# A change to a kernel

A Trainium2 kernel in raw Bass. Each change is traced through the code before it is run; then its result is given, and at the end why.

## The inputs

From the reference program:

~~~python
D_MODEL = 1024
BATCH = 1
SEQ = 256
DEPTH = 1
HEAD_DIM = 64
SWA_HEADS = 8
SWA_KV_HEADS = 2
SWA_WINDOW = 128
SWA_BLOCK = 128
RNN_WIDTH = D_MODEL
RNN_BLOCKS = 16
RNN_BLOCK_WIDTH = RNN_WIDTH // RNN_BLOCKS
RNN_CONV = 4
RGLRU_C = 8.0
MOBA_HEADS = 8
MOBA_BLOCK = 256
MOBA_TOPK = 3
NUM_BUCKETS = 32
MAX_DISTANCE = 2048
D_FF = 2816
FFN_CONV = 3
RMS_EPS = 1e-6
NEG_INF = -1e30
N_BRANCH = 3
SWA_Q = SWA_HEADS * HEAD_DIM
SWA_KV = SWA_KV_HEADS * HEAD_DIM
MOBA_W = MOBA_HEADS * HEAD_DIM
IN_WIDTHS = (SWA_Q, SWA_KV, SWA_KV, RNN_WIDTH, RNN_WIDTH, MOBA_W, MOBA_W, MOBA_W, N_BRANCH * D_MODEL)
IN_OFFSETS = tuple(sum(IN_WIDTHS[:i + 1]) for i in range(len(IN_WIDTHS) - 1))
D_IN = sum(IN_WIDTHS)
D_MIX = SWA_Q + RNN_WIDTH + MOBA_W
DEPTH_2 = 2
CHUNK = 64
MEM_LEN = 256
HEAD_GROUP = 64
A_WIDTH = 384
B_WIDTH = 320
C_WIDTH = 320
MIX_WIDTH = A_WIDTH + B_WIDTH + C_WIDTH
N_MIX_GROUPS = MIX_WIDTH // HEAD_GROUP
C_GROUPS = C_WIDTH // HEAD_GROUP
A_KERNEL = 31
X_HEADS = 4
def setup_inputs(seed=0):
    out = dict(first_inputs(seed))
    for name, value in second_inputs(seed + 1).items():
        if name != "x":
            out[name + "_2"] = value
    return out
def setup_inputs(seed=0):
    import zlib
    import numpy as np
    out = dict(_drawn_inputs(seed))
    spreads = {}
    factors = {'norm_mix': 2.819,
     'qnorm_a': 4.773,
     'knorm_a': 8.0,
     'sinks': 5.302,
     'rnn_conv_b': 4.051,
     'rnn_gate_a_b': 8.0,
     'rnn_gate_x_b': 8.0,
     'qnorm_c': 6.119,
     'knorm_c': 8.0,
     'ffn_conv_b': 4.348,
     'ln_a_g_2': 3.002,
     'ln_a_b_2': 3.082,
     'ln_c_g_2': 3.085,
     'ln_c_b_2': 4.079,
     'norm_x_g_2': 7.356,
     'norm_mem_g_2': 4.947,
     'norm_final_g_2': 8.449,
     'norm_ffn_g_2': 3.677}
    for name, (base, spread) in spreads.items():
        noise = np.random.default_rng([zlib.crc32(name.encode()), seed]).standard_normal(out[name].shape)
        drawn = base * np.exp(spread * noise) if base else spread * noise
        out[name] = __import__('jax').numpy.asarray(drawn.astype(out[name].dtype))
    for name, factor in factors.items():
        out[name] = (out[name] * factor).astype(out[name].dtype)
    return out
~~~

## The kernel

This version passes the check below. Parts that the changes do not touch are left out, as marked.

~~~python
from contextlib import ExitStack
import numpy as np
import concourse.bass as bass
from concourse import mybir
ALU = mybir.AluOpType
ACT = mybir.ActivationFunctionType
F32 = mybir.dt.float32
F32R = mybir.dt.float32r
U32 = mybir.dt.uint32
I32 = mybir.dt.int32
AX_X = mybir.AxisListType.X
P = 128
T = 256
TB = T // P
D = 1024
DC = D // P
# ... lines 17 to 23 left out
NE = 8
# ... lines 25 to 28 left out
RAW = 6
# ... lines 30 to 67 left out
def plan(w):
# ... lines 69 to 103 left out
    for j in range(4):
        for b in range(3):
            dense("g", w_in, [(GL + b * D + j * 256, 256)], "act")
# ... lines 107 to 115 left out
    for l in range(2):
# ... lines 117 to 128 left out
        for j in range(4):
            dense(f"xv{l}", w["w_xkv_2"][l], [(D + j * 256, 256)], "dve")
# ... lines 131 to 143 left out
def build_program(nc, w, onehot, out, bias_dram):
# ... lines 145 to 166 left out
                plain_no[n] = len(plain_no)
            else:
                split_no[n] = len(split_no)
            total[n % RAW] += 16 * len(parts)
            landed_at[n] = total[n % RAW]
            size_of[n] = 256 * max(p[1] + p[2] for p in parts)
            n += 1
    n_split = len(split_no)
    mod_slots = [first_slot[g] for m in ("mod1", "mod2", "mod3") for g in stage_groups[m]]
    ctx = ExitStack()
    with ctx:
        def sb(name, shape, dt=F32):
            return ctx.enter_context(nc.sbuf_tensor(name, shape, dt))
        sems = {}
        def sem(name):
            if name not in sems:
                sems[name] = ctx.enter_context(nc.semaphore(name))
            return sems[name]
        raw = sb("raw", [P, RAW, SLOT])
        whi = sb("whi", [P, SPLIT, SLOT], F32R)
        wlo = sb("wlo", [P, SPLIT, SLOT], F32R)
# ... lines 188 to 193 stand in the diff
        arena = sb("arena", [P, 5888])
        vec = sb("vec", [P, N_VEC])
        mod = sb("mod", [P, 48])
        gain = sb("gain", [P, DC])
        coef = sb("coef", [P, DC])
        tiny = sb("tiny", [P, 8, DC])
        cact = sb("cact", [P, DC])
        rt = sb("rt", [P, T])
        ident = sb("ident", [P, P])
        ones = sb("ones", [P, P])
        hsel = sb("hsel", [P, 162])
        spread = sb("spread", [P, 512])
        sinks = sb("sinks", [P, 8])
        consts = sb("consts", [P, 4])
        small = sb("small", [P, 2, 8])
        pair = ctx.enter_context(nc.psum_tensor("pair", [P, PAIRS, 2, 512], F32))
        misc = ctx.enter_context(nc.psum_tensor("misc", [P, 4, 512], F32))
        banks = pair[:, :, :, :].rearrange("p a b c -> p (a b) c")
        flag = sb("flag", [1, 1], I32)
        rw = sb("rw", [P, DC, NE])
        logit = sb("logit", [P, TB, NE])
        best = sb("best", [P, TB, 8])
        besti = sb("besti", [P, TB, 8], U32)
        topw = sb("topw", [P, TB, 4])
# ... lines 218 to 223 stand in the diff
            v = arena[:, at:at + size]
            if len(shape) == 1:
                return v
            names = "abc"[:len(shape)]
            return v.rearrange(f"p ({' '.join(names)}) -> p {' '.join(names)}",
                               **{k: s for k, s in zip(names, shape)})
        stage_rows = aview(0, NV, P)
        start_sq = aview(3072, DC, T)
        oh = arena[0:32, 2048:2048 + T]
        relb = arena[0:32, 2400:2400 + NHEAD]
        brow = arena[0:NHEAD, 2560:2560 + 512]
        x_tok = work[:, :, :].rearrange("p a b -> p (a b)").rearrange("p (i d) -> p i d", i=TB)
        qa, ka, qc, kc = aview(0, 4, T), aview(1024, 2, T), aview(1536, 4, T), aview(2560, 4, T)
        va, vc = aview(3584, TB, 128), aview(3840, TB, 512)
        qk = aview(0, 14, T)
        qk_sq = aview(4864, 2, 2, T)
        s_buf = [work[:, 0:2, :].rearrange("p a b -> p (a b)")[:, 0:384],
                 work[:, 2:4, :].rearrange("p a b -> p (a b)")[:, 0:384]]
        pt_buf = [work[:, 4:6, :].rearrange("p a b -> p (a b)")[:, 0:384],
                  aview(4864, 384)]
        bias_buf = [work[:, 6, :].rearrange("p (a b) -> p a b", a=2), work[:, 7, :].rearrange("p (a b) -> p a b", a=2)]
# ... lines 245 to 247 left out
        xrp, yg = aview(0, DC, T + 3), aview(2080, DC, T)
        gw = aview(4128, 2, DC, HD)
        xc = aview(5152, 2, T)
        wmul = [aview(4128, 4, T), banks[:, 0:2, :].rearrange("p a (c t) -> p (a c) t", t=T)]
        tmp2 = aview(5152, 2, T)
        g_sig = aview(0, 2, 6, T)
        mrg = aview(3072, 2, 2, T)
        mrg2 = aview(4096, 2, 2, T)
        acc = aview(0, 3, 2, T)
        sg = aview(1536, 3, T)
        uf = aview(2304, 3, T)
        y8 = aview(0, DC, T)
        yap = aview(2048, 3, T + 30)
        cg = aview(2048 + 858, 3, T)
        prod = aview(2048 + 858 + 768, 3, T + 2)
        vb = aview(2048 + 858 + 768 + 774, 3, T)
        sgm = aview(5216, 2, T)
        vcb = cg
        wflat = work[:, :, :].rearrange("p a b -> p (a b)")
        vtok = wflat[:, 0:768].rearrange("p (i f) -> p i f", i=TB)
        wst = wflat[:, 768:768 + 640].rearrange("p (g j) -> p g j", g=5)
        wsl = wflat[:, 1408:1408 + 640].rearrange("p (g j) -> p g j", g=5)
        gb = aview(5216, 3, P)
        sq3 = cg
        m_tok = work[:, :, :].rearrange("p a b -> p (a b)").rearrange("p (i d) -> p i d", i=TB)
        m_sq = oph[:, 0:8, :].rearrange("p a b -> p (a b)").rearrange("p (i d) -> p i d", i=TB)
        queries, keys_at = [b[:, 0:8, :] for b in (oph, opl)], [b[:, 8:16, :] for b in (oph, opl)]
        values_at = [b[:, 16:24, :].rearrange("p a b -> p (a b)").rearrange("p (i d) -> p i d", i=TB) for b in (oph, opl)]
# ... lines 276 to 287 stand in the diff
        tri = rt[:, 0:P]
        def x_bank(l, h):
            return pair[:, 1 - pair_seq[stage_groups[f"xo{l}"][0]] % PAIRS, h % 2, :]
        def exps(h):
            return 3 * (h + 1) if h < 8 else 24 + 2 * (h - 7)
        def gate_last(j):
            return 1 if j == 0 else 6 * j - 1
        @block.sync
        def _(sp):
            def vector_loads():
                sp.wait_ge(sem("rows_cleared"), 1)
                for name, rows in VEC:
                    r = VROW[name]
                    if name in DOUBLED:
                        for half in (0, 64):
                            sp.dma_start(stage_rows[r % P:r % P + 1, r // P, half:half + 64], w[name])\
                                .then_inc(sem("vec_landed"), 16)
                        continue
                    if name in PIECEWISE:
                        per = rows // 3
                        src = w[name] if len(w[name].shape) == 2 else w[name].rearrange("l k c -> (l k) c")
# ... lines 309 to 316 left out
                    dims = "abc"[:len(flat.shape) - 1]
                    if len(flat.shape) == 1:
                        flat = flat.rearrange("(r p) -> r p", p=P)
                    elif len(flat.shape) == 2:
# ... lines 321 to 332 left out
                sp.dma_start(sinks[:], bass.AP(w["sinks"].tensor, 0, [[0, P], [1, 8]])).then_inc(sem("table_landed"), 16)
# ... lines 334 to 337 left out
            for _, slots, _ in groups:
                for parts, _ in slots:
# ... lines 340 to 345 left out
                    dst = raw[:, n % RAW, :].rearrange("p (c m) -> p c m", m=256)
                    for src, c0, nc_, col, width, at_ in parts:
                        sp.dma_start(dst[:, c0:c0 + nc_, at_:at_ + width],
# ... lines 349 to 352 left out
            def source(e, k):
# ... lines 354 to 359 left out
                return wd[e, row:row + 256, :].rearrange("(c p) m -> p c m", p=P), D
            def load(E, e, k):
                r = (n_dense + k) % RAW
                sp.wait_ge(sem("lo_ready"), E * MOE_SLOTS + (n_split + k - RAW + 1))
# ... lines 364 to 384 left out
        def _(pool):
# ... lines 386 to 390 left out
            link(pool.memset(ident[:], 0.0))
            link(pool.affine_select(out=ident[:], in_=ident[:], compare_op=ALU.not_equal, fill=1.0, base=0,
                                    pattern=[[-1, P]], channel_multiplier=1))
            link(pool.memset(ones[:], 1.0))
# ... lines 395 to 413 left out
            for h in range(NHEAD):
                if h >= 2:
                    pool.wait_ge(sem("att_scores"), h - 1)
                pool.dma_start(bias_buf[h % 2], bass.AP(bias_dram.tensor, h * 512, [[1, P], [P, 2], [1, P]]))\
# ... lines 418 to 424 left out
            for l in range(2):
# ... lines 426 to 436 left out
                for k in range(3):
                    for half in range(2):
# ... lines 439 to 441 left out
                        pool.dma_start(gb[64 * half:64 * half + 64, k, :],
                                       bass.AP(w["gmlp_b_2"].tensor, (l * 5 + g) * P, [[0, 64], [1, P]]))\
# ... lines 444 to 452 left out
            pool.iota(iota, pattern=[[1, P]], base=0, channel_multiplier=0,
                      allow_small_or_imprecise_dtypes=True).then_inc(sem("moe_consts"), 1)
        @block.scalar
        def _(act):
            st = {"hi": 0}
            def ahead(n):
                while st["hi"] <= min(n, n_dense - 1):
# ... lines 460 to 468 left out
                    act.copy(whi[:, i % SPLIT, 0:size], raw[:, s % RAW, 0:size]).then_inc(sem("hi_ready"), 1)
# ... lines 470 to 474 left out
            def norm(name, src, after, shift=None):
# ... lines 476 to 482 left out
                act.activation(rt[:], misc[:, 0, 0:T], ACT.Sqrt, bias=consts[:, 0:1], scale=1.0 / D)\
# ... lines 484 to 486 left out
            def high(name, shift=None):
                k = NORM[name]
                for c in range(DC):
                    act.wait_ge(sem("h_scaled"), DC * k + c + 1)
                    if shift is None:
                        act.copy(hh[:, c], work[:, c]).then_inc(sem("h_hi"), 1)
# ... lines 493 to 495 left out
            def mod_row(j):
                act.wait_ge(sem("plain_used"), j + 1)
                act.copy(mrow(j), banks[0:1, 2 + j % 2, 0:T]).then_inc(sem("mod_row"), 1)
            act.wait_ge(sem("c_landed"), 16)
            act.activation(cact[:], cact[:], ACT.Silu).then_inc(sem("c_ready"), 1)
            for j in range(8):
                mod_row(j)
                if j < 4:
                    act.wait_ge(sem("x_turned"), j + 1)
                    act.copy(xT[:, 2 * j:2 * j + 2, :], banks[:, j % 2, :].rearrange("p (c t) -> p c t", c=2))\
# ... lines 506 to 508 left out
                if j == 5:
                    act.wait_ge(sem("squares_summed"), 1)
                    act.activation(rt[:], misc[:, 0, 0:T], ACT.Sqrt, bias=consts[:, 0:1], scale=1.0 / D)\
# ... lines 512 to 519 left out
            act.activation(tiny[:, 1], tiny[:, 0], ACT.Exp, scale=-1.0).then_inc(sem("act_start"), 1)
# ... lines 521 to 523 left out
            for stage, dst in tiles:
                for j, g in enumerate(stage_groups[stage]):
# ... lines 526 to 529 left out
                    act.copy(dst[:, 2 * j:2 * j + 2, :], ps).then_inc(sem("act_read"), 1)
                    i += 1
            for j, g in enumerate(stage_groups["va"]):
                ps = group(g)
                act.copy(va, ps[:, :, 0:P]).then_inc(sem("act_read"), 1)
            act.wait_ge(sem("qk_ss"), 7)
            act.activation(rt[:], misc[:, 0, 0:T], ACT.Sqrt, bias=consts[:, 0:1], scale=1.0 / HD)\
                .then_inc(sem("root_ready"), 1)
            for j, g in enumerate(stage_groups["vc"]):
                ps = group(g)
                act.copy(vc[:, :, j * 256:(j + 1) * 256], ps).then_inc(sem("act_read"), 1)
# ... lines 541 to 551 left out
            def turned(h):
# ... lines 553 to 555 left out
                act.copy(pt_buf[h % 2], misc[:, 2, 0:384]).then_inc(sem("att_pt_sb"), 1)
            def out_high(i):
                act.wait_ge(sem("att_o"), 2 * i + 2)
                chunk = i if i < 4 else 8 + i
                act.copy(oph[:, chunk], banks[:, i % 2, 0:T]).then_inc(sem("att_out_hi"), 1)
# ... lines 561 to 573 left out
            for j, g in enumerate(stage_groups["xr"]):
                ps = group(g)
                act.copy(xrp[:, 2 * j:2 * j + 2, 3:3 + T], ps).then_inc(sem("act_read"), 1)
# ... lines 577 to 592 left out
            for u in range(DC):
                act.activation(wmul[u // 4][:, u % 4], xrp[:, u, 3:3 + T], ACT.Tanh, scale=coef[:, u:u + 1]).then_inc(sem("rnn_tanh"), 1)
            mod_row(16)
            for u in range(DC):
                act.wait_ge(sem("rnn_tanh"), u + 1)
                act.activation(xrp[:, u, 3:3 + T], xrp[:, u, 3:3 + T], ACT.Exp, scale=coef[:, u:u + 1])\
                    .then_inc(sem("rnn_a"), 1)
            for half in range(2):
                mod_row(17 + half)
                act.wait_ge(sem("rnn_w"), 4 * (half + 1))
                act.activation(wmul[half], wmul[half], ACT.Sqrt, scale=-1.0, bias=consts[:, 1:2]).then_inc(sem("rnn_mult"), 1)
            for half in range(2):
                mod_row(19 + half)
                act.wait_ge(sem("rnn_ob"), half + 1)
                act.copy(oph[:, 4 + 4 * half:8 + 4 * half, :], work[:, 4 * half:4 * half + 4, :]).then_inc(sem("rnn_ob_hi"), 1)
# ... lines 608 to 614 left out
            for j in range(4):
# ... lines 616 to 623 left out
                act.copy(oph[:, 16 + 2 * j:18 + 2 * j, :], mrg[:, j % 2]).then_inc(sem("merged_hi"), 1)
# ... lines 625 to 627 left out
            for j in range(FC + 2):
                if j < FC:
# ... lines 630 to 632 left out
                    for m in range(2):
                        act.activation(acc[:, j % 3, m], ps[:, m], ACT.Identity,
                                       scale=vec[:, fw + 88 + 22 * m + j:fw + 89 + 22 * m + j],
# ... lines 636 to 639 left out
                if j >= 2:
                    act.wait_ge(sem("u_ready"), j - 1)
                    act.copy(oph[:, j - 2], uf[:, (j - 2) % 3]).then_inc(sem("u_hi"), 1)
            for l in range(2):
# ... lines 644 to 653 left out
                act.activation(tiny[:, 1, 0:2], tiny[:, 0, 0:2], ACT.Sqrt, bias=consts[:, 0:1], scale=1.0 / D)\
                    .then_inc(sem("mem_rt"), 1)
                ps = group(stage_groups[f"mix_bg{l}"][0])
                act.copy(y8[:, 3:5, :], ps).then_inc(sem("act_read"), 1)
                ps = group(stage_groups[f"mix_bgcg{l}"][0])
                act.copy(y8[0:64, 5, :], ps[0:64, 0]).then_inc(sem("mix_bg2"), 1)
                act.copy(cg[:, 2, :], ps[:, 1]).then_inc(sem("act_read"), 1)
                ps = group(stage_groups[f"mix_cg{l}"][0])
                act.copy(cg[:, 0:2, :], ps).then_inc(sem("act_read"), 1)
                mg = VROW["norm_mem_g_2"] + DC * l
                for c in range(DC):
                    act.wait_ge(sem("mem_turned"), 4 * l + c // 2 + 1)
                    act.activation(oph[:, c], misc[:, c // 2, (c % 2) * T:(c % 2 + 1) * T], ACT.Copy,
                                   scale=vec[:, mg + c:mg + c + 1]).then_inc(sem("mem_hi"), 1)
# ... lines 668 to 675 left out
                def keys(j):
                    ps = group(stage_groups[f"xk{l}"][j])
                    act.copy(keys_at[0][:, 2 * j:2 * j + 2, :], ps).then_inc(sem("kvq_hi"), 1)
                def values(j):
                    ps = group(stage_groups[f"xv{l}"][j])
                    act.copy(values_at[0][:, :, j * 256:(j + 1) * 256], ps).then_inc(sem("kvq_hi"), 1)
# ... lines 682 to 685 left out
                act.activation(rt[:], misc[:, 1, 0:T], ACT.Sqrt, bias=consts[:, 0:1], scale=1.0 / 320).then_inc(sem("root_ready"), 1)
                keys(1)
                for i in range(TB):
                    act.wait_ge(sem("v_turned"), 2 * l + i + 1)
                    act.copy(vtok[:, i, :], misc[:, 2 + i, 0:384]).then_inc(sem("spatial_ready"), 1)
                keys(2)
                act.wait_ge(sem("ws_turned"), l + 1)
                act.copy(wst[:, 0:4, :], misc[:, 0, :].rearrange("p (g j) -> p g j", g=4)).then_inc(sem("spatial_ready"), 1)
                act.copy(wst[:, 4, :], misc[:, 1, 0:P]).then_inc(sem("spatial_ready"), 1)
# ... lines 695 to 699 left out
                act.activation(rt[:], misc[:, 1, 0:T], ACT.Sqrt, bias=consts[:, 0:1], scale=1.0 / 384).then_inc(sem("root_ready"), 1)
# ... lines 701 to 710 left out
                act.activation(rt[:], misc[:, 0, 0:T], ACT.Sqrt, bias=consts[:, 0:1], scale=1.0 / 64)\
                    .then_inc(sem("root_ready"), 1)
                values(2)
                for c in range(DC):
                    act.wait_ge(sem("y_scaled"), DC * l + c + 1)
                    act.copy(hh[:, c], work[:, c]).then_inc(sem("y_hi"), 1)
                values(3)
                norm(f"x{l}", xT, f"mixout{l}")
                for j, g in enumerate(stage_groups[f"xq{l}"]):
                    ps = group(g)
                    act.copy(queries[0][:, 2 * j:2 * j + 2, :], ps).then_inc(sem("kvq_hi"), 1)
                ahead(first_slot[stage_groups[f"xo{l}"][0]] + 2)
                def xexp(h):
# ... lines 724 to 727 left out
                    for i in range(TB):
                        act.activation(xp[:, b, i], misc[:, b, i * T:(i + 1) * T], ACT.Exp, bias=small[:, b, 2 + i:3 + i],
                                       scale=1.0 / 16, accum_out=small[:, b, 4 + i:5 + i]).then_inc(sem("x_exp"), 1)
                def x_out(h):
                    act.wait_ge(sem("x_o"), 4 * l + h + 1)
                    act.copy(hh[:, 2 * h:2 * h + 2, :], x_bank(l, h).rearrange("p (a b) -> p a b", a=2)).then_inc(sem("xo_hi"), 1)
                xexp(0)
                for h in range(4):
# ... lines 736 to 739 left out
                    act.copy(queries[0][:, 2 * h:2 * h + 2, :], misc[:, 2 + h % 2, :].rearrange("p (a b) -> p a b", a=2))\
# ... lines 741 to 745 left out
                if l == 0:
                    ups2 = stage_groups["up2"]
                    for j in range(FC + 1):
# ... lines 749 to 753 left out
                        if j >= 1:
                            act.wait_ge(sem("dve_read"), reads_at[ups2[j - 1]])
                            act.copy(oph[:, j - 1], uf[:, (j - 1) % 3]).then_inc(sem("u2_hi"), 1)
            ahead(n_dense - 1)
            for q in range(4):
# ... lines 759 to 762 left out
                act.copy(hn_tok[:, q // 2, (q % 2) * 512:(q % 2 + 1) * 512], banks[:, q, :]).then_inc(sem("hn_tok"), 1)
            def moe_hi(E, k):
                r, q = (n_dense + k) % RAW, (n_split + k) % SPLIT
                act.wait_ge(sem(f"landed{r}"), E * (16 * JE) + (total[r] + 16 * (k // RAW + 1)))
                act.wait_ge(sem("slot_used"), E * MOE_SLOTS + (n_split + k - SPLIT + 1))
                act.copy(whi[:, q, :], raw[:, r, :]).then_inc(sem("hi_ready"), 1)
            def moe_expert(e, u, p):
                E, Q = e + NE * p, e + (NE + 1) * p
                st["k"] = 2
                def upto(k):
                    while st["k"] <= k:
                        moe_hi(E, st["k"])
                        st["k"] += 1
                def hidden_hi(j):
                    act.wait_ge(sem("m_hT"), E * JE + (j + 1))
                    act.copy(h_hi[j % 2], misc[:, 1 if j == JE - 1 else 0, :]).then_inc(sem("m_hhi"), 1)
                for j in range(JE):
                    upto(gate_last(j) + 2)
                    act.wait_ge(sem("slot_used"), E * MOE_SLOTS + (n_split + gate_last(j) + 1))
                    act.activation(sil[:, j % 2], pair[:, j % 2, 0, :], ACT.Silu).then_inc(sem("m_sil"), 1)
                    if j >= 1:
# ... lines 784 to 790 stand in the diff
                    act.copy(xg_hi[1 - u][:, half * 512:(half + 1) * 512], misc[:, 1 - half, :]).then_inc(sem("m_xhi"), 1)
# ... lines 792 to 798 stand in the diff
                    act.copy(xg_hi[0][:, half * 512:(half + 1) * 512], misc[:, 1 - half, :]).then_inc(sem("m_xhi"), 1)
                with act.Fori(0, NE // 2) as i:
                    for u in range(2):
                        moe_expert(2 * i + u, u, p)
            moe_hi(0, 0)
            moe_hi(0, 1)
            moe_pass(0)
            act.wait_ge(sem("overflow_known"), 1)
            over = act.value_load(flag[0:1, 0:1], min_val=0, max_val=1)
            with act.If(over > 0):
                moe_pass(1)
            act.wait_ge(sem("moe_added"), 1)
            for c in range(0, DC, 4):
                act.activation(work[:, c:c + 4, :], xT[:, c:c + 4, :], ACT.Square).then_inc(sem("fin_act"), 1)
            act.wait_ge(sem("fin_pe"), 1)
            act.activation(rt[:], misc[:, 0, 0:T], ACT.Sqrt, bias=consts[:, 0:1], scale=1.0 / D).then_inc(sem("fin_act"), 1)
            for i in range(TB):
                for b in range(2):
                    act.wait_ge(sem("fin_pe"), 1 + 2 * i + b + 1)
                    act.copy(hn_tok[:, i, b * 512:(b + 1) * 512], banks[:, 2 * i + b, :]).then_inc(sem("fin_act"), 1)
                act.wait_ge(sem("fin_act"), 3 + 2 * i + 2)
# ... lines 820 to 822 left out
        def _(pe):
# ... lines 824 to 860 left out
            def mod_columns(j):
                pe.wait_ge(sem("mod_row"), j + 1)
                for m in range(2):
                    ins = pe.matmul(misc[:, 3, 2 * j + m:2 * j + m + 1], mrow(j)[:, m * P:(m + 1) * P], ones[0:1, 0:1],
# ... lines 865 to 869 left out
            def mod_half(j, half, lag):
# ... lines 871 to 875 left out
                for c in range(4 * half, 4 * half + 4):
                    ins = pe.matmul(banks[0:1, 2 + j % 2, 0:T], cact[:, c:c + 1], raw[:, n % RAW, c * 256:(c + 1) * 256],
# ... lines 878 to 880 left out
            def sums(k, j, squares=work):
                pe.wait_ge(sem("sq_ready"), 4 * k + j + 1)
                for c in (2 * j, 2 * j + 1):
                    ins = pe.matmul(misc[:, 0, 0:T], ones[:], squares[:, c], start=(c == 0), stop=(c == DC - 1))
# ... lines 885 to 898 left out
            for j in range(8):
                mod_slot(j, 2 if j >= 2 else 0)
                if j < 4:
                    if j >= 2:
                        pe.wait_ge(sem("x_copied"), j - 1)
                    for c in (2 * j, 2 * j + 1):
                        for i in range(TB):
                            ins = pe.transpose(banks[:, j % 2, (c % 2) * T + i * P:(c % 2) * T + (i + 1) * P],
                                               x_tok[:, i, c * P:(c + 1) * P], ident[:])
# ... lines 908 to 910 left out
                if j == 6:
                    pe.wait_ge(sem("vec_landed"), 16 * N_VEC_DMAS)
                    pe.wait_ge(sem("root_ready"), 1)
                    for v in range(NV):
                        pe.transpose(misc[:, v // 4, (v % 4) * P:(v % 4 + 1) * P], stage_rows[:, v, :], ident[:])\
# ... lines 916 to 969 left out
            for h in range(NHEAD):
# ... lines 971 to 973 left out
                for i in range(3):
                    ins = pe.transpose(misc[:, 2, i * P:(i + 1) * P], s_buf[h % 2][:, i * P:(i + 1) * P], ident[:])
# ... lines 976 to 985 left out
                pe.matmul(banks[half, i % 2, 0:T], v[:, 0], pt_buf[h % 2][:, 0:T], start=True, stop=False)
                pe.matmul(banks[half, i % 2, P:T], v[:, 1], pt_buf[h % 2][:, T:384], start=False, stop=True)\
# ... lines 988 to 1036 left out
            for l in range(2):
                k0 = NORM[f"mix{l}"]
                first = True
                for stage in ("mixa", "mix_bg", "mix_bgcg", "mix_cg", "mix_bin", "mix_binuv", "mix_u", "mix_v"):
# ... lines 1041 to 1043 left out
                    if stage == "mix_bgcg":
                        pe.wait_ge(sem("mem_scaled"), 2 * (l + 1))
                        for c in range(DC):
                            for i in range(TB):
                                ins = pe.transpose(misc[:, c // 2, (c % 2) * T + i * P:(c % 2) * T + (i + 1) * P],
                                                   m_tok[:, i, c * P:(c + 1) * P], ident[:])
# ... lines 1050 to 1057 left out
                def over_v(src, bank, name):
                    pe.matmul(misc[:, bank, 0:T], ones[64:128, :], src[64:128, 0], start=True, stop=False)
                    pe.matmul(misc[:, bank, 0:T], ones[:], src[:, 1], start=False, stop=False)
                    pe.matmul(misc[:, bank, 0:T], ones[:], src[:, 2], start=False, stop=True).then_inc(sem(name), 1)
# ... lines 1062 to 1067 left out
                for i in range(TB):
                    for t in range(3):
                        ins = pe.transpose(misc[:, 2 + i, t * P:(t + 1) * P], vb[:, t, i * P:(i + 1) * P], ident[:])
# ... lines 1071 to 1073 left out
                for g in range(5):
                    dst = misc[:, 0, g * P:(g + 1) * P] if g < 4 else misc[:, 1, 0:P]
                    ins = pe.transpose(dst, wsl[:, g, :], ident[:])
# ... lines 1077 to 1087 left out
                for t in range(3):
                    ins = pe.matmul(misc[:, 0, 0:T], ones[:], y8[:, t], start=(t == 0), stop=(t == 2))
# ... lines 1090 to 1092 left out
                for t in range(3):
                    ins = pe.matmul(misc[:, 1, 0:T], ones[:], sq3[:, t], start=(t == 0), stop=(t == 2))
# ... lines 1095 to 1126 left out
                for h in range(4):
# ... lines 1128 to 1131 left out
                    for mc in range(2):
                        for i in range(TB):
                            at = mc * T + i * P
                            ins = pe.transpose(misc[:, 2 + h % 2, at:at + P], xp[:, b, i, mc * P:(mc + 1) * P], ident[:])
# ... lines 1136 to 1159 left out
            for i in range(TB):
                for c in range(DC):
                    ins = pe.transpose(banks[:, 2 * i + c // 4, (c % 4) * P:(c % 4 + 1) * P], work[:, c, i * P:(i + 1) * P], ident[:])
                    if c % 4 == 3:
                        ins.then_inc(sem("hn_turned"), 1)
            pe.wait_ge(sem("picked"), 1)
            pe.wait_ge(sem("moe_consts"), 2)
            sel = pick[:, 0]
            pe.matmul(misc[:, 0, 0:NE], tri, sel[:, 0], start=True, stop=True)
            pe.matmul(misc[:, 0, NE:2 * NE], tri, sel[:, 1], start=True, stop=False)
            pe.matmul(misc[:, 0, NE:2 * NE], ones[:], sel[:, 0], start=False, stop=True)
            pe.matmul(misc[:, 0, 16:16 + NE], ones[:], sel[:, 0], start=True, stop=False)
            pe.matmul(misc[:, 0, 16:16 + NE], ones[:], sel[:, 1], start=False, stop=True).then_inc(sem("ranked"), 1)
            pe.wait_ge(sem("hn_tok"), 4)
            def gather(Q):
                pe.wait_ge(sem("m_gt"), Q + 1)
                for half in range(2):
                    for c in range(4):
                        f = (4 * half + c) * P
                        for i in range(TB):
                            ins = pe.matmul(misc[:, 1 - half, c * P:(c + 1) * P], hn_tok[:, i, f:f + P], place[:, i, :],
                                            start=(i == 0), stop=(i == 1))
# ... lines 1182 to 1192 stand in the diff
                def gate_or_up(j, kind):
                    for half in range(2):
                        k = (0 if j == 0 else 6 * j - 2) + 2 * kind + half
                        q = (n_split + k) % SPLIT
                        pe.wait_ge(sem("lo_ready"), E * MOE_SLOTS + (n_split + k + 1))
                        for c in range(4):
                            x = slice((4 * half + c) * P, (4 * half + c + 1) * P)
                            col = slice(c * 512, (c + 1) * 512)
                            ins = three(pair[:, j % 2, kind, :], whi[:, q, col], wlo[:, q, col], xg_hi[u][:, x], xg_lo[u][:, x],
                                        half == 0 and c == 0, half == 1 and c == 3, True)
                        ins.then_inc(sem("slot_used"), 1)
                def turn(j):
                    pe.wait_ge(sem("m_mul"), E * JE + (j + 3))
                    bank = 1 if j == JE - 1 else 0
                    if j == JE - 1:
                        pe.wait_ge(sem("m_xlo"), Q * 2 + 3)
                    for c in range(4):
                        ins = pe.transpose(misc[:, bank, c * P:(c + 1) * P], sh[:, j % 2, c * P:(c + 1) * P], ident[:])
                    ins.then_inc(sem("m_hT"), 1)
                def down(j):
# ... lines 1213 to 1218 stand in the diff
                        pe.wait_ge(sem("lo_ready"), E * MOE_SLOTS + (n_split + k + 1))
                        for c in range(2):
                            x = slice((2 * half + c) * P, (2 * half + c + 1) * P)
                            for m in range(2):
                                col = slice(c * D + m * 512, c * D + (m + 1) * 512)
                                ins = three(misc[:, 2 + m, :], whi[:, q, col], wlo[:, q, col], h_hi[j % 2][:, x], h_lo[j % 2][:, x],
                                            j == 0 and half == 0 and c == 0, j == JE - 1 and half == 1 and c == 1, True)
                        ins.then_inc(sem("slot_used"), 1)
                for j in range(JE):
                    if j == 0:
                        pe.wait_ge(sem("m_xlo"), Q * 2 + 2)
                        pe.wait_ge(sem("m_added"), Q * 4 + 4)
                        pe.wait_ge(sem("m_mul"), E * JE + 2)
                    elif j == 1:
                        pe.wait_ge(sem("m_mul"), E * JE + 1)
                    else:
                        pe.wait_ge(sem("m_mul"), E * JE + (j + 1))
                    gate_or_up(j, 0)
                    if j >= 1:
                        turn(j - 1)
                    gate_or_up(j, 1)
                    if j >= 1:
                        down(j - 1)
# ... lines 1242 to 1250 stand in the diff
                scatter(Q, 1 - u, E + 1)
                down(JE - 1)
            def moe_pass(p):
                gather((NE + 1) * p)
                with pe.Fori(0, NE // 2) as i:
                    for u in range(2):
                        moe_expert(2 * i + u, u, p)
                pe.wait_ge(sem("m_mul"), NE * (p + 1) * JE + 2)
                pe.wait_ge(sem("m_added"), 4 * ((NE + 1) * p + NE) + 4)
                scatter(0, 1, NE * (p + 1) + 1)
            moe_pass(0)
            pe.wait_ge(sem("overflow_known"), 1)
            over = pe.value_load(flag[0:1, 0:1], min_val=0, max_val=1)
            with pe.If(over > 0):
                pe.wait_ge(sem("m_added"), 4 * (NE + 1) + 4)
                moe_pass(1)
            for c in range(DC):
                if c % 4 == 0:
                    pe.wait_ge(sem("fin_act"), c // 4 + 1)
                ins = pe.matmul(misc[:, 0, 0:T], ones[:], work[:, c], start=(c == 0), stop=(c == DC - 1))
            ins.then_inc(sem("fin_pe"), 1)
            for i in range(TB):
                for c in range(DC):
                    pe.wait_ge(sem("fin_scaled"), c + 1)
                    ins = pe.transpose(banks[:, 2 * i + c // 4, (c % 4) * P:(c % 4 + 1) * P], work[:, c, i * P:(i + 1) * P], ident[:])
# ... lines 1276 to 1278 left out
        def _(dve):
# ... lines 1280 to 1284 left out
            def ahead(n):
                while st["lo"] <= min(n, n_dense - 1):
# ... lines 1287 to 1293 left out
                    dve.tensor_tensor(wlo[:, i % SPLIT, 0:size], raw[:, s % RAW, 0:size],
                                      whi[:, i % SPLIT, 0:size].bitcast(F32), ALU.subtract).then_inc(sem("lo_ready"), 1)
# ... lines 1296 to 1302 left out
            def low(dst, src, hi, name):
                dve.tensor_tensor(dst, src, hi.bitcast(F32), ALU.subtract).then_inc(sem(name), 1)
            def norm(name, src, gains, shift=None):
# ... lines 1306 to 1312 left out
                def lowered(c):
# ... lines 1314 to 1316 left out
                    else:
                        dve.scalar_tensor_tensor(hl[:, c], work[:, c], mod[:, shift + c:shift + c + 1],
                                                 hh[:, c].bitcast(F32), ALU.add, ALU.subtract).then_inc(sem("h_lo"), 1)
# ... lines 1320 to 1403 left out
            def out_low(i):
                chunk = i if i < 4 else 8 + i
                dve.wait_ge(sem("att_out_hi"), i + 1)
                low(opl[:, chunk], banks[:, i % 2, 0:T], oph[:, chunk], "att_out_lo")
# ... lines 1408 to 1523 left out
            for l in range(2):
# ... lines 1525 to 1553 left out
                for c in range(DC):
                    dve.wait_ge(sem("mem_hi"), DC * l + c // 2 * 2 + 2)
                    dve.scalar_tensor_tensor(opl[:, c], misc[:, c // 2, (c % 2) * T:(c % 2 + 1) * T], vec[:, mg + c:mg + c + 1],
                                             oph[:, c].bitcast(F32), ALU.mult, ALU.subtract).then_inc(sem("mem_lo"), 1)
# ... lines 1558 to 1606 left out
                for t in range(3):
# ... lines 1608 to 1610 left out
                    link(dve.tensor_tensor(tmp, ps, gb[p, t, :].unsqueeze(1).to_broadcast([p.stop - p.start, TB, P]), ALU.add))
# ... lines 1612 to 1689 left out
                link(dve.max_index(besti[:, i], best[:, i], logit[:, i]))
            dve.tensor_tensor(topw[:, :, 0], best[:, :, 1], best[:, :, 0], ALU.subtract).then_inc(sem("top_gap"), 1)
            link(dve.tensor_copy(topw[:, :, 2:4], besti[:, :, 0:2]))
            for i in range(TB):
                for k in range(2):
                    ins = dve.tensor_scalar(pick[:, k, i], iota[:, 0:NE], topw[:, i, 2 + k:3 + k], None, ALU.is_equal)
            link(ins)
            dve.wait_ge(sem("top_exp"), 1)
            link(dve.tensor_scalar(topw[:, :, 2], topw[:, :, 1], 1.0, None, ALU.add))
            link(dve.reciprocal(topw[:, :, 3], topw[:, :, 2]))
            link(dve.tensor_tensor(topw[:, :, 2], topw[:, :, 1], topw[:, :, 3], ALU.mult))
            for i in range(TB):
                link(dve.tensor_scalar(comb[:, i], pick[:, 0, i], topw[:, i, 3:4], None, ALU.mult))
                link(dve.scalar_tensor_tensor(comb[:, i], pick[:, 1, i], topw[:, i, 2:3], comb[:, i], ALU.mult, ALU.add))
            dve.tensor_tensor(pick[:, 0], pick[:, 0], pick[:, 1], ALU.add).then_inc(sem("picked"), 1)
            dve.wait_ge(sem("picked"), 1)
            dve.wait_ge(sem("ranked"), 1)
            link(dve.memset(rankm[:], -1e4))
            link(dve.scalar_tensor_tensor(rankm[:, :, 0:NE], misc[:, 0, 0:TB * NE].rearrange("p (i e) -> p i e", i=TB), 1.0,
                                          pick[:, 0], ALU.add, ALU.mult))
            link(dve.tensor_scalar(rankm[:, :, 0:NE], rankm[:, :, 0:NE], -1.0, None, ALU.add))
# ... lines 1711 to 1717 stand in the diff
            def moe_lo(E, k):
# ... lines 1719 to 1731 stand in the diff
                    dve.wait_ge(sem("m_s"), S * 4 + (r + 1))
                    dve.tensor_tensor(xT[:, 2 * r:2 * r + 2, :], banks[:, r, :].rearrange("p (a b) -> p a b", a=2),
                                      xT[:, 2 * r:2 * r + 2, :], ALU.add).then_inc(sem("m_added"), 1)
            def moe_expert(e, u, p):
                E, Q = e + NE * p, e + (NE + 1) * p
                st["k"] = 2
                def upto(k):
                    while st["k"] <= k:
                        moe_lo(E, st["k"])
                        st["k"] += 1
                def hidden_lo(j):
                    dve.wait_ge(sem("m_hhi"), E * JE + (j + 1))
                    low(h_lo[j % 2], misc[:, 1 if j == JE - 1 else 0, :], h_hi[j % 2], "m_hlo")
                for j in range(JE):
                    upto(gate_last(j) + 2)
# ... lines 1747 to 1755 stand in the diff
                    dve.tensor_tensor(sh[:, j % 2, :], pair[:, j % 2, 1, :], sil[:, j % 2], ALU.mult).then_inc(sem("m_mul"), 1)
                upto(MOE_SLOTS - 1)
                for half in range(2):
                    dve.wait_ge(sem("m_xhi"), Q * 2 + (3 + half))
                    low(xg_lo[1 - u][:, half * 512:(half + 1) * 512], misc[:, 1 - half, :],
                        xg_hi[1 - u][:, half * 512:(half + 1) * 512], "m_xlo")
# ... lines 1762 to 1774 stand in the diff
                with dve.Fori(0, NE // 2) as i:
                    for u in range(2):
                        moe_expert(2 * i + u, u, p)
                added((NE + 1) * p + NE)
            moe_lo(0, 0)
            moe_lo(0, 1)
            dve.wait_ge(sem("hn_turned"), 4)
            moe_pass(0)
            over = dve.value_load(flag[0:1, 0:1], min_val=0, max_val=1)
            with dve.If(over > 0):
                moe_pass(1)
                dve.wait_ge(sem("m_added"), 8 * (NE + 1) + 4)
            dve.wait_ge(sem("m_added"), 4 * (NE + 1) + 4)
            dve.memset(small[:, 1, 3:4], 0.0).then_inc(sem("moe_added"), 1)
            dve.wait_ge(sem("fin_act"), 3)
            link(dve.reciprocal(rt[:], rt[:]))
            for c in range(DC):
                dve.scalar_tensor_tensor(work[:, c], xT[:, c], col("norm_final_g_2", c), rt[:], ALU.mult, ALU.mult)\
                    .then_inc(sem("fin_scaled"), 1)
_INS = ['x', 'c', 'w_mod', 'b_mod', 'norm_mix', 'norm_ffn', 'w_in', 'qnorm_a', 'knorm_a', 'sinks', 'rnn_conv_w',
        'rnn_conv_b', 'rnn_gate_a_w', 'rnn_gate_a_b', 'rnn_gate_x_w', 'rnn_gate_x_b', 'rnn_lambda', 'qnorm_c',
# ... lines 1796 to 1800 left out
def lay_out(nc, inputs):
    arrays, w = {}, {}
    for name in _INS:
        a = np.ascontiguousarray(inputs[name])
        arrays[f"in_{name}_dram"] = a
        w[name] = nc.dram_tensor(f"in_{name}_dram", a.shape, mybir.dt.from_np(a.dtype), kind="ExternalInput").ap()
    arrays["bucket_onehot_dram"] = bucket_onehot()
    onehot = nc.dram_tensor("bucket_onehot_dram", (32, T), F32, kind="ExternalInput").ap()
    out = nc.dram_tensor("out_0_dram", (1, T, D), F32, kind="ExternalOutput").ap()
# ... lines 1810 to 1819 left out
~~~

## The check

Each version is built for the chip and then run in the instruction-level simulator with its race detector on. The run must end, and the outputs must be finite and agree with the reference within bounds. A version can fail by a data race, a semaphore race, a deadlock, NaN or inf, wrong values, a read of memory that it has not written, or a refusal by the build. The simulator fills memory that was never written with NaN and refuses most reads of bytes that still belong to an earlier tile.

## Change 1, to the kernel above

~~~diff
--- before.py
+++ after.py
@@ -188,6 +188,8 @@
         xT = sb("xT", [P, DC, T])
         hh = sb("hh", [P, DC, T], F32R)
         hl = sb("hl", [P, DC, T], F32R)
+        with nc.sbuf_tensor("opf", [P, 2, 24 * T], F32) as opf:
+            pass
         oph = sb("oph", [P, 24, T], F32R)
         opl = sb("opl", [P, 24, T], F32R)
         work = sb("work", [P, DC, T])
@@ -218,6 +220,8 @@
         pick = sb("pick", [P, 2, TB, NE])
         comb = sb("comb", [P, TB, NE])
         rankm = sb("rankm", [P, TB, NE + 2])
+        weigh = sb("weigh", [P, TB])
+        weigh_slot = sb("weigh_slot", [P, 1])
         block = ctx.enter_context(nc.Block())
         def aview(at, *shape):
             size = int(np.prod(shape))
@@ -276,12 +280,11 @@
         xp = aview(0, 2, 2, T)
         hn_tok = aview(0, TB, D)
         place = wflat[:, 128:384].rearrange("p (i s) -> p i s", i=TB)
-        place_w = wflat[:, 384:640].rearrange("p (i s) -> p i s", i=TB)
-        comb_t = wflat[:, 640:1152].rearrange("p (b t) -> p b t", b=2)
-        ye = aview(2048, D)
         sil, sh = aview(3072, 2, 512), aview(4096, 2, 512)
         ohf, olf = oph[:, :, :].rearrange("p a b -> p (a b)"), opl[:, :, :].rearrange("p a b -> p (a b)")
         xg_hi, xg_lo = [ohf[:, b * D:(b + 1) * D] for b in range(2)], [olf[:, b * D:(b + 1) * D] for b in range(2)]
+        ye_hi, ye_lo = ohf[:, 3 * D:4 * D], olf[:, 3 * D:4 * D]
+        comb_t = [ohf[:, 4 * D + b * T:4 * D + (b + 1) * T] for b in range(2)]
         h_hi = [ohf[:, 2 * D + b * 512:2 * D + (b + 1) * 512] for b in range(2)]
         h_lo = [olf[:, 2 * D + b * 512:2 * D + (b + 1) * 512] for b in range(2)]
         iota = aview(5120, P)
@@ -784,7 +787,9 @@
                         hidden_hi(j - 1)
                     if j == 4:
                         act.wait_ge(sem("m_ct"), E + 1)
-                        act.copy(comb_t[:, u], misc[:, 1, 0:T]).then_inc(sem("m_c"), 1)
+                        act.copy(comb_t[u], misc[:, 1, 0:T]).then_inc(sem("m_c"), 1)
+                        act.wait_ge(sem("m_yl"), E + 1)
+                        act.copy(weigh_slot[:], misc[:, 1, T:T + 1]).then_inc(sem("m_w"), 1)
                 upto(MOE_SLOTS - 1)
                 for half in range(2):
                     act.wait_ge(sem("m_x"), Q * 2 + (3 + half))
@@ -792,7 +797,9 @@
                 hidden_hi(JE - 1)
                 upto(MOE_SLOTS + 1)
                 act.wait_ge(sem("slot_used"), E * MOE_SLOTS + (n_split + MOE_SLOTS))
-                act.copy(ye, misc[:, 2:4, :].rearrange("p a b -> p (a b)")).then_inc(sem("m_yc"), 1)
+                act.wait_ge(sem("m_w"), E + 1)
+                act.activation(ye_hi, misc[:, 2:4, :].rearrange("p a b -> p (a b)"), ACT.Copy, scale=weigh_slot[:])\
+                    .then_inc(sem("m_yc"), 1)
             def moe_pass(p):
                 for half in range(2):
                     act.wait_ge(sem("m_x"), 2 * (NE + 1) * p + half + 1)
@@ -1182,11 +1189,13 @@
                     ins.then_inc(sem("m_x"), 1)
             def scatter(S, cb, E):
                 pe.wait_ge(sem("m_yc"), E)
+                pe.wait_ge(sem("m_yl"), E)
                 pe.wait_ge(sem("m_c"), E)
                 for r in range(4):
                     for m in range(2):
                         f = (2 * r + m) * P
-                        ins = pe.matmul(banks[:, r, m * T:(m + 1) * T], ye[:, f:f + P], comb_t[:, cb], start=True, stop=True)
+                        pe.matmul(banks[:, r, m * T:(m + 1) * T], ye_hi[:, f:f + P], comb_t[cb], start=True, stop=False)
+                        ins = pe.matmul(banks[:, r, m * T:(m + 1) * T], ye_lo[:, f:f + P], comb_t[cb], start=False, stop=True)
                     ins.then_inc(sem("m_s"), 1)
             def moe_expert(e, u, p):
                 E, Q = e + NE * p, e + (NE + 1) * p
@@ -1213,6 +1222,7 @@
                     pe.wait_ge(sem("m_hlo"), E * JE + (j + 1))
                     if j == 0:
                         pe.wait_ge(sem("m_yc"), E + 1)
+                        pe.wait_ge(sem("m_yl"), E + 1)
                     for half in range(2):
                         k = (6 * j + 8 if j < JE - 1 else 6 * j + 4) + half
                         q = (n_split + k) % SPLIT
@@ -1242,9 +1252,12 @@
                     if j == 3:
                         pe.wait_ge(sem("m_gw"), E + 1)
                         for i in range(TB):
-                            ins = pe.transpose(misc[:, 1, i * P:(i + 1) * P], place_w[:, i, :], ident[:])
+                            pe.transpose(misc[:, 1, i * P:(i + 1) * P], place[:, i, :], ident[:])
+                        for i in range(TB):
+                            ins = pe.matmul(misc[:, 1, T:T + 1], place[:, i, :], weigh[:, i:i + 1], start=(i == 0), stop=(i == TB - 1))
                         ins.then_inc(sem("m_ct"), 1)
                 pe.wait_ge(sem("m_c"), E + 2)
+                pe.wait_ge(sem("m_w"), E + 1)
                 pe.wait_ge(sem("m_hlo"), E * JE + (JE - 1))
                 gather(Q + 1)
                 turn(JE - 1)
@@ -1711,7 +1724,8 @@
             link(dve.tensor_reduce(small[:, 0, 0:1], misc[:, 0, 16:16 + NE], AX_X, ALU.max))
             link(dve.tensor_scalar(small[:, 0, 1:2], small[:, 0, 0:1], float(P), None, ALU.is_gt))
             dve.tensor_copy(flag[0:1, 0:1], small[0:1, 0, 1:2]).then_inc(sem("overflow_known"), 1)
-            dve.memset(ye, 0.0).then_inc(sem("m_yc"), 1)
+            dve.memset(opf[:, 0, 3 * D:4 * D], 0.0).then_inc(sem("m_yc"), 1)
+            dve.memset(opf[:, 1, 3 * D:4 * D], 0.0).then_inc(sem("m_yl"), 1)
             dve.memset(small[:, 1, 0:1], 0.0).then_inc(sem("m_c"), 1)
             dve.memset(small[:, 1, 1:2], 0.0).then_inc(sem("m_mul"), 2)
             dve.memset(small[:, 1, 2:3], 0.0).then_inc(sem("m_added"), 4)
@@ -1719,13 +1733,9 @@
                 r, q = (n_dense + k) % RAW, (n_split + k) % SPLIT
                 dve.wait_ge(sem("hi_ready"), E * MOE_SLOTS + (n_split + k + 1))
                 dve.tensor_tensor(wlo[:, q, :], raw[:, r, :], whi[:, q, :].bitcast(F32), ALU.subtract).then_inc(sem("lo_ready"), 1)
-            def placed(dst, e, weighted, name):
+            def placed(dst, e, name):
                 for i in range(TB):
-                    if weighted:
-                        ins = dve.tensor_scalar(dst[:, i], iota, rankm[:, i, bass.ds(e, 1)], comb[:, i, bass.ds(e, 1)],
-                                                ALU.is_equal, ALU.mult)
-                    else:
-                        ins = dve.tensor_scalar(dst[:, i], iota, rankm[:, i, bass.ds(e, 1)], None, ALU.is_equal)
+                    ins = dve.tensor_scalar(dst[:, i], iota, rankm[:, i, bass.ds(e, 1)], None, ALU.is_equal)
                 ins.then_inc(sem(name), 1)
             def added(S):
                 for r in range(4):
@@ -1747,9 +1757,10 @@
                     if j >= 1:
                         hidden_lo(j - 1)
                     if j == 2:
-                        placed(place_w, e, True, "m_gw")
+                        dve.tensor_copy(weigh[:].rearrange("p (i o) -> p i o", o=1), comb[:, :, bass.ds(e, 1)]).then_inc(sem("m_gw"), 1)
                     if j == 5:
-                        placed(place, e + 1, False, "m_gt")
+                        dve.wait_ge(sem("m_ct"), E + 1)
+                        placed(place, e + 1, "m_gt")
                     upto(gate_last(j) + 4)
                     dve.wait_ge(sem("slot_used"), E * MOE_SLOTS + (n_split + gate_last(j) + 3))
                     dve.wait_ge(sem("m_sil"), E * JE + (j + 1))
@@ -1762,13 +1773,16 @@
                 hidden_lo(JE - 1)
                 added(Q)
                 upto(MOE_SLOTS + 1)
+                dve.wait_ge(sem("m_yc"), E + 2)
+                dve.scalar_tensor_tensor(ye_lo, misc[:, 2:4, :].rearrange("p a b -> p (a b)"), weigh_slot[:], ye_hi.bitcast(F32),
+                                         ALU.mult, ALU.subtract).then_inc(sem("m_yl"), 1)
             def moe_pass(p):
                 if p:
                     dve.tensor_scalar(rankm[:, :, 0:NE], rankm[:, :, 0:NE], -float(P), None, ALU.add).then_inc(sem("pass_ready"), 1)
                     dve.wait_ge(sem("pass_ready"), 2)
-                dve.memset(comb_t[:, 1], 0.0).then_inc(sem("pass_ready"), 1)
+                dve.memset(opf[:, 0, 4 * D + T:4 * D + 2 * T], 0.0).then_inc(sem("pass_ready"), 1)
                 dve.wait_ge(sem("pass_ready"), 1 + 2 * p)
-                placed(place, 0, False, "m_gt")
+                placed(place, 0, "m_gt")
                 for half in range(2):
                     dve.wait_ge(sem("m_xhi"), 2 * (NE + 1) * p + half + 1)
                     low(xg_lo[0][:, half * 512:(half + 1) * 512], misc[:, 1 - half, :], xg_hi[0][:, half * 512:(half + 1) * 512], "m_xlo")
~~~

### Trace

1. The hunks in order.
- `opf` [P,2,6144] F32 is opened and closed just before `oph` and `opl`.
- `weigh` (8 bytes) and `weigh_slot` (4 bytes) are new.
- `place_w` and the old `comb_t` and `ye` go; `ye_hi`, `ye_lo` and `comb_t` now lie in `ohf`/`olf`.
- ACT at j == 4 copies `comb_t[u]`, then `weigh_slot` (`m_w`). At the end of an expert it writes `ye_hi` scaled (`m_yc`).
- `scatter` has two F32R products and an `m_yl` wait.
- `down(0)` gains an `m_yl` wait.
- PE at j == 3 transposes `place` and adds a one-column product in misc bank 1. An `m_w` wait stands before `gather(Q + 1)`.
- DVE has new start memsets through `opf`, `placed` without weights, `weigh` at j == 2, an `m_ct` wait at j == 5, `ye_lo` at the end, and a `comb_t` memset through `opf`.

2. Addresses. `oph` holds 24*256 = 6144 floats. `xg_hi` takes 0..2047, `h_hi` 2048..3071, `ye_hi` 3072..4095 and `comb_t` 4096..4607. Nothing overlaps and the end is inside 6144. In `olf`, `ye_lo` takes 3072..4095, beside `xg_lo` and `h_lo`.

3. Does `opf` name the same bytes? It closes before `oph` opens, so its range is free again. Two tensors of 24576 bytes each then fill the same 49152 bytes if allocation continues from the released point. `opf[:, 0, 3*D:4*D]` is `ye_hi`, `opf[:, 1, 3*D:4*D]` is `ye_lo`, and `opf[:, 0, 4*D+T:4*D+2*T]` is `comb_t[1]`. The peak does not grow from this. The allocator is not printed; a stack-like context allocation gives these addresses. The zeros are written as F32 under one name and read as F32R under another, and zero has the same bits in both. Permanent growth is a few bytes.

4. Are those bytes free at the start memsets? `oph` chunks 12 to 17 served the second feed-forward and the attention keys and values. DVE has already waited for `ranked`, raised by a PE product after all of those. The Trainium skill's TensorE page says matmuls start and complete in program order, so the earlier PE reads are finished.

5. Operands. The `place` transposes and the product with `weigh[:, i:i + 1]` are F32 throughout, output [128,1] in `misc[:, 1, T:T+1]`. `start=True` there clears bits in bank 1 and leaves the transposed data, as the PSUM page of the Trainium skill states; nothing accumulates onto that data. The scatter pairs run start/stop=False, then False/True, for m = 0 before m = 1 starts, so the second clear harms no open group. `ye_lo` has one PSUM tensor input, one SBUF input and a [P,1] scalar, the form already used for `opl` from `misc`. The ACT Copy with an AP scale is also used for `mem_hi`.

6. Values. The slot weight is the sum over tokens of place[token, slot]*weigh[token], exactly the weight of the slot's one token. An empty slot gets 0. Before, the weight sat in the transposed placement; now it multiplies y, and the transposed placement holds 0 or 1, exact in F32R. hi + lo carries y*w. The combined result is the same.

7. Is `place` still expert e's at PE j == 3? For expert 0 it comes from `placed(place, 0, "m_gt")`. For expert E it comes from j == 5 of E-1, and `gather` waited `m_gt` for it. The overwrite with e+1 waits `m_ct >= E + 1`, raised by the last product reading `place`. The reads are closed on both sides.

8. `weigh`: DVE writes at j == 2 of E. PE's previous read ended with `m_ct` = E, awaited by DVE at j == 5 of E-1. PE waits `m_gw >= E + 1` before reading. Ordered.

9. `weigh_slot`: ACT writes at j == 4 after `m_yl >= E + 1`. The start memset gives 1 and each expert adds 1, so for E = 0 the value 1 suffices; for E = 3 the value 4 means expert 2's `ye_lo` is done; for E = 7 the value is 8. ACT then waits `m_w >= E + 1` before using the scale, so the same-engine read after write is covered. DVE waits `m_yc >= E + 2`, which follows that wait.

10. Bank 1: could `gather(Q + 1)` write it while ACT reads column T? PE waits `m_c >= E + 2` and `m_w >= E + 1`. DVE's last bank 1 read, `hidden_lo(JE - 1)` of E-1, precedes `m_gw` in DVE order, so it cannot meet the new ACT read either.

11. Banks 2 and 3: ACT reads them for `ye_hi`, then DVE for `ye_lo` after `m_yc`. PE's next write there is `down(0)` of the next expert E', waiting both at E'+1. For E' = 1 that is 2 and 2, the values after expert 0. No two engines meet.

12. `ye_hi` and `ye_lo` overwrites: scatter in expert E reads E-1's data, before `down(JE - 1)`. ACT waits for `slot_used` at that last slot before writing, and DVE follows ACT. `comb_t[u]` was last read by the scatter in expert E-1; `m_ct` of E comes later on PE. No early overwrite.

13. Can the new waits cycle? DVE at j == 5 needs `m_ct`; its j == 4 multiply already needed PE's gate 4, which follows the j == 3 block. ACT at j == 4 needs `m_yl` of E-1, which needs ACT's earlier `m_yc`. `m_yc` needs only slots and `m_w`. DVE's final `upto(MOE_SLOTS + 1)` needs ACT copies that ACT issues before `ye_hi`. `added(Q)` needs a scatter waiting on E-1's values. No ring forms.

14. Pass ends. After expert 7, `m_yc`, `m_yl` and `m_c` are 9, and the last scatter waits 9. If pass 1 runs, its first scatter (E = 8) also waits 9 and multiplies expert 7's finite `ye` by the zeroed `comb_t[1]`. That memset follows `added(8)`, hence the last scatter's reads, and `m_gt` orders it before PE.

15. Semaphore order: DVE's first `m_yc` increment precedes ACT's, since PE's `down(0)` waited for it. `m_yl` has only DVE and `m_w` only ACT as source.

16. Forecast: no fault follows from the printed lines. The riskiest access is the zero fill through `opf` read through `ye_hi`, closed by the allocation order of step 3 and the `m_yc`/`m_yl` waits in `scatter`; what remains is whether the builder accepts that alias.

Verdict before the run: it passes the check (chance of passing: 82 in 100).

### Result

The version read memory that it had not written, or went out of bounds.

~~~text
RuntimeError: Attempt to read data for sbuf tensor oph (id: 13) accessed memory that's potentially conflicting with
  - opf (line 191, 
~~~

## Trying a fix

The message refuses a read through `oph` (id 13) because its bytes potentially conflict with `opf`; line 191 is where change 1 opens `opf`, and the text is cut after that number. `opf` closes before `oph` and `opl` open, so its range is reused. The DVE memsets later write floats 3072..4095 of both halves and 4352..4607 of the first through `opf`. The first `scatter` reads these as `ye_hi`, `ye_lo` and `comb_t[1]`, so the writer's and reader's tensors differ although step 3's addresses coincide. Semaphores order the accesses but do not change the owner. All three zero fills need to be written through `oph` and `opl`, with F32R outputs. Subtracting the finite `iota` from itself supplies +0.0; a DVE subtraction into F32R is already the form of `low`.

~~~diff
--- before.py
+++ after.py
@@ -189,6 +189,4 @@
         hh = sb("hh", [P, DC, T], F32R)
         hl = sb("hl", [P, DC, T], F32R)
-        with nc.sbuf_tensor("opf", [P, 2, 24 * T], F32) as opf:
-            pass
         oph = sb("oph", [P, 24, T], F32R)
         opl = sb("opl", [P, 24, T], F32R)
@@ -1725,6 +1723,9 @@
             link(dve.tensor_scalar(small[:, 0, 1:2], small[:, 0, 0:1], float(P), None, ALU.is_gt))
             dve.tensor_copy(flag[0:1, 0:1], small[0:1, 0, 1:2]).then_inc(sem("overflow_known"), 1)
-            dve.memset(opf[:, 0, 3 * D:4 * D], 0.0).then_inc(sem("m_yc"), 1)
-            dve.memset(opf[:, 1, 3 * D:4 * D], 0.0).then_inc(sem("m_yl"), 1)
+            def zeroed(dst, n, name):
+                src = iota.unsqueeze(1).to_broadcast([P, n, P])
+                dve.tensor_tensor(dst.rearrange("p (a b) -> p a b", a=n), src, src, ALU.subtract).then_inc(sem(name), 1)
+            zeroed(ye_hi, DC, "m_yc")
+            zeroed(ye_lo, DC, "m_yl")
             dve.memset(small[:, 1, 0:1], 0.0).then_inc(sem("m_c"), 1)
             dve.memset(small[:, 1, 1:2], 0.0).then_inc(sem("m_mul"), 2)
@@ -1781,5 +1782,5 @@
                     dve.tensor_scalar(rankm[:, :, 0:NE], rankm[:, :, 0:NE], -float(P), None, ALU.add).then_inc(sem("pass_ready"), 1)
                     dve.wait_ge(sem("pass_ready"), 2)
-                dve.memset(opf[:, 0, 4 * D + T:4 * D + 2 * T], 0.0).then_inc(sem("pass_ready"), 1)
+                zeroed(comb_t[1], TB, "pass_ready")
                 dve.wait_ge(sem("pass_ready"), 1 + 2 * p)
                 placed(place, 0, "m_gt")
~~~

Every access to the zeroed ranges now names `oph` or `opl`, and `opf` is gone, so that conflict cannot recur. Counts stay one increment per fill; 8 * 128 and 2 * 128 match the widths 1024 and 256. DVE already reads `iota` for `pick`, and nothing printed overwrites it. Space does not grow. The remaining risks are acceptance of two broadcast inputs with an F32R output and a fault that the early stop hid; the ordering in steps 8 to 15 makes the latter less likely. Chance of passing: 83 in 100.

The patched version passed the check.

The run confirms that removing `opf` and filling all three ranges through their own views satisfies the check, with the two broadcast inputs and F32R output accepted. The patched version was not run on a chip. It removes the conflict of names that the check refused, keeping the change and adding no wait. If the addresses coincide as step 3 has them, the same zeros reach the same bytes as before, so the patch only quiets the check and mends nothing that a chip would meet. The allocator is not printed, and the message as printed does not say which range of `oph` was read; it gives up the plain `memset` for a subtraction that needs a finite `iota`. No run tested the `ye_lo` or `comb_t[1]` fill alone.

## Why change 1 failed

The deciding rule comes from the message and the stated check: the simulator refuses most reads of bytes that still belong to another tensor. Before the change the fills were safe because `dve.memset(ye, 0.0)` and `dve.memset(comb_t[:, 1], 0.0)` wrote through the same views that the scatter read.

Only the checker objects, as far as the code shows: with coinciding addresses the bits and the order are right. Chip behaviour was not run.

The trace in hindsight. Step 3 asked "Does `opf` name the same bytes?" Its account of the addresses is not what failed: it stopped there and did not ask whether a write under the closed `opf` counts as a write of `oph`. The check's refusal of bytes that belong to an earlier tile, set beside the order of opening and closing, pointed the other way.

Step 16 drew the false conclusion, "no fault follows from the printed lines". It named this very access as the riskiest, but called it closed by allocation order and semaphores. Neither changes which tensor owns the bytes. It also left the doubt to the builder, while the refusal is one of a read.

Recounts in steps 2, 9 and 14 hold, and the patched version passed with the change's new waits left as they were. The trace named no second fault, and the run showed none.

To carry over. When a change writes through a scratch tensor whose context has already closed and reads the bytes through a tensor placed over it, check ownership by name as well as address and order. This simulator refuses most such reads even where the bits and semaphores are right.
